# A change to a kernel

A Trainium2 kernel in raw Bass. Each change is traced through the code before it is run; then its result is given, and at the end why.

## The inputs

From the reference program:

~~~python
D_MODEL = 1024
BATCH = 1
SEQ = 128
DEPTH = 2
DEC_BATCH = 1
DEC_SEQ = 2048
PAST_LEN = 256
GRID_W = 64
N_MIXERS = 2
N_ATTN_LAYERS = (DEPTH + 1) // 2
N_MLSTM_LAYERS = DEPTH // 2
HEAD_DIM = 64
N_HEADS = D_MODEL // HEAD_DIM
N_KV_HEADS = N_HEADS // 4
GROUP = N_HEADS // N_KV_HEADS
WINDOW = 128
QBLK = 128
KWIN = QBLK + 2 * WINDOW
ROPE_BASE = 10000.0
ATTN_Q_DIM = N_HEADS * HEAD_DIM
ATTN_KV_DIM = N_KV_HEADS * HEAD_DIM
ATTN_IN_DIM = 2 * ATTN_Q_DIM + 2 * ATTN_KV_DIM
M_HEADS = 8
M_HD = D_MODEL // M_HEADS
M_DIM = M_HEADS * M_HD
M_CHUNK = 64
M_IN_DIM = 5 * M_DIM + 4 * M_HEADS
EPS = 1e-6
kernel_name = 'hybrid_dit_swa_mlstm_step'
_drawn_inputs = setup_inputs
def setup_inputs(seed: int = 0) -> dict:
    key = jax.random.key(seed)
    ks = jax.random.split(key, 24)
    def nrm(k, shape, s):
        return s * jax.random.normal(k, shape, dtype=jnp.float32)
    D = D_MODEL
    i_bias = nrm(ks[19], (N_MLSTM_LAYERS, 2, M_HEADS), 0.1)
    f_bias = 3.0 + nrm(ks[20], (N_MLSTM_LAYERS, 2, M_HEADS), 0.5)
    b_gates = jnp.stack([i_bias[:, 0], f_bias[:, 0], i_bias[:, 1], f_bias[:, 1]], axis=1).reshape(N_MLSTM_LAYERS, 4 * M_HEADS)
    return {
        'x_prompt': nrm(ks[0], (BATCH, SEQ, D), 1.0),
        'x_sample': nrm(ks[1], (DEC_BATCH, DEC_SEQ, D), 1.0),
        'cache_k': nrm(ks[2], (DEC_BATCH, N_ATTN_LAYERS, PAST_LEN, N_KV_HEADS, HEAD_DIM), 1.0),
        'cache_v': nrm(ks[3], (DEC_BATCH, N_ATTN_LAYERS, PAST_LEN, N_KV_HEADS, HEAD_DIM), 1.0),
        'state_C': nrm(ks[4], (DEC_BATCH, N_MLSTM_LAYERS, 2, M_HEADS, M_HD, M_HD), 0.5),
        'state_n': nrm(ks[5], (DEC_BATCH, N_MLSTM_LAYERS, 2, M_HEADS, M_HD), 0.5),
        'state_m': nrm(ks[6], (DEC_BATCH, N_MLSTM_LAYERS, 2, M_HEADS), 0.5),
        'c': nrm(ks[7], (DEC_BATCH, D), 1.0),
        'c_ctx': nrm(ks[8], (D,), 1.0),
        'attn_norm_w': 1.0 + nrm(ks[9], (N_ATTN_LAYERS, D), 0.02),
        'attn_ada_w': nrm(ks[10], (N_ATTN_LAYERS, D, 3 * D), 0.5 * D ** -0.5),
        'attn_ada_b': nrm(ks[11], (N_ATTN_LAYERS, 3 * D), 0.02),
        'attn_w_in': nrm(ks[12], (N_ATTN_LAYERS, D, ATTN_IN_DIM), D ** -0.5),
        'attn_sink': nrm(ks[13], (N_ATTN_LAYERS, N_HEADS), 0.5),
        'attn_w_out': nrm(ks[14], (N_ATTN_LAYERS, ATTN_Q_DIM, D), ATTN_Q_DIM ** -0.5),
        'mlstm_norm_w': 1.0 + nrm(ks[15], (N_MLSTM_LAYERS, D), 0.02),
        'mlstm_ada_w': nrm(ks[16], (N_MLSTM_LAYERS, D, 3 * D), 0.5 * D ** -0.5),
        'mlstm_ada_b': nrm(ks[17], (N_MLSTM_LAYERS, 3 * D), 0.02),
        'mlstm_w_in': nrm(ks[18], (N_MLSTM_LAYERS, D, M_IN_DIM), D ** -0.5),
        'mlstm_b_gates': b_gates,
        'mlstm_w_out': nrm(ks[21], (N_MLSTM_LAYERS, M_DIM, D), M_DIM ** -0.5),
        'final_norm_w': 1.0 + nrm(ks[22], (D,), 0.02),
    }
def setup_inputs(seed=0):
    import zlib
    import numpy as np
    out = dict(_drawn_inputs(seed))
    spreads = {}
    factors = {'state_m': 11.548,
     'attn_norm_w': 2.898,
     'attn_sink': 64.0,
     'final_norm_w': 21.443,
     'cache_k': 8.0,
     'cache_v': 8.0,
     'state_C': 3.294,
     'state_n': 3.922}
    for name, (base, spread) in spreads.items():
        noise = np.random.default_rng([zlib.crc32(name.encode()), seed]).standard_normal(out[name].shape)
        drawn = base * np.exp(spread * noise) if base else spread * noise
        out[name] = __import__('jax').numpy.asarray(drawn.astype(out[name].dtype))
    for name, factor in factors.items():
        out[name] = (out[name] * factor).astype(out[name].dtype)
    return out
~~~

## The kernel

This version passes the check below. Parts that the changes do not touch are left out, as marked.

~~~python
import math
from contextlib import ExitStack
import concourse.bass as bass
from concourse import mybir
F32 = mybir.dt.float32
F32R = mybir.dt.float32r
BF16 = mybir.dt.bfloat16
ALU = mybir.AluOpType
ACT = mybir.ActivationFunctionType
AX = mybir.AxisListType
ds = bass.ds
P = 128
D = 1024
KT = D // P
SAMPLE = 2048
NS = SAMPLE // P
CTX = NS
NT = NS + 1
T = NT * P
PAST = 256
HD = 64
NKV = 4
NHEAD = 16
MH = 8
# ... lines 25 to 27 left out
GROUPS = [(0, 4), (4, 8), (8, 11), (11, 14), (14, 17)]
NG = len(GROUPS)
KLAT = PAST
KREQ = KLAT + SAMPLE
KCOLS = KREQ + P
# ... lines 33 to 52 left out
def at(n):
    return n + 1
class Shelf:
    def __init__(self, nc, base):
        self.nc, self.at = nc, base
# ... lines 58 to 63 left out
def first_stage(E, s_first_lo):
    nc = E.nc
    tiles_only, gate_take, columns, late = (Shelf(nc, E.attn_where + x) for x in (0, 18432, 22528, 32000))
    sem = lambda n: E.semaphore(n)
    s_ident, s_vecrows, s_wmask, s_cond, s_bias = (sem(x) for x in (
        "ident_loaded", "vec_rows_loaded", "window_mask_loaded", "cond_loaded", "bias_rows_loaded"))
    s_raw, s_whi = (sem(x) for x in ("first_w_loaded", "first_w_hi"))
    s_exp, s_silu, s_sel, s_vec, s_vecs = (sem(x) for x in (
        "cond_exp", "cond_silu", "row_sum_selector", "vec_turned", "vec_copied"))
    s_ck, s_ckt, s_ckc, s_cko = (sem(x) for x in ("ck_loaded", "ck_turned", "ck_copied", "ck_stored"))
    s_ada = [sem(f"ada_loaded{j}") for j in range(4)]
    s_prod, s_row, s_gsum, s_grow, s_gst, s_turned, s_mod = (sem(x) for x in (
        "adaln_products", "adaln_rows", "gate_rows_summed", "gate_rows_ready", "gate_rows_stored",
# ... lines 77 to 94 stand in the diff
    rows = [E.arena[:, 7, j * 512:(j + 1) * 512] for j in range(2)]
    gate_rows = [gate_take("gate_rows_biased", [34, D])[:, :],
                 E.arena[0:34, :, :].rearrange("p a n -> p (a n)")[:, 5 * D + 512:6 * D + 512]]
    grow, gbias = [t[0:2, :] for t in gate_rows], [t[32:34, :] for t in gate_rows]
# ... lines 99 to 107 stand in the diff
    cond_of = lambda n: 1 if n == CTX else 0
    is_gate = lambda n: n % 6 >= 4
# ... lines 110 to 116 stand in the diff
        if used_by[n] is not None:
            sp.wait_ge(s_prod, used_by[n] + 1)
        sp.dma_start(ada[n], w[0].rearrange("(p k) m -> p k m", k=KT)[:, :, c * 512:(c + 1) * 512]).then_inc(s_ada[n % 4], 16)
    def load_bias(sp, layer):
        b = E.a["attn_ada_b"] if layer == 0 else E.a["mlstm_ada_b"]
        for r in range(2):
            sp.dma_start(gbias[layer][r:r + 1, :], b[:, 2 * D:3 * D]).then_inc(s_bias, 16)
    def sync(sp, load_sinks):
        for n in range(4):
            load_chunk(sp, n)
# ... lines 127 to 143 stand in the diff
        sp.wait_ge(s_grow, 4)
        sp.dma_start(E.gates_dram[1], grow[1]).then_inc(s_gst, 16)
# ... lines 146 to 167 stand in the diff
            if n == 2:
# ... lines 169 to 171 left out
    def scalar(act):
        with nc.allow_non_contiguous_dma(reason="short vectors"):
            act.dma_start(cnd[:, 0, :], E.a["c"].rearrange("a (p k) -> p (a k)", k=KT)).then_inc(s_cond, 16)
            act.dma_start(cnd[:, 1, :], E.a["c_ctx"].rearrange("(p k) -> p k", k=KT)).then_inc(s_cond, 16)
            act.dma_start(E.ident[:, :], E.a["ident"]).then_inc(s_ident, 16)
            act.dma_start(vecrows[0:8, :], E.a["attn_norm_w"].rearrange("a (k p) -> (a k) p", p=P)).then_inc(s_vecrows, 16)
            act.dma_start(vecrows[8:24, :], E.a["attn_ada_b"][:, 0:2 * D].rearrange("a (k p) -> (a k) p", p=P)).then_inc(s_vecrows, 16)
            act.dma_start(vecrows[24:32, :], E.a["mlstm_norm_w"].rearrange("a (k p) -> (a k) p", p=P)).then_inc(s_vecrows, 16)
# ... lines 180 to 188 stand in the diff
            act.wait_ge(s_x[n % NX], 16 * (n // NX + 1))
            act.activation(junk, xb[n % NX][:, :].rearrange("p (k t) -> p k t", k=KT), ACT.Square, accum_out=ss[:, n:n + 1]).then_inc(s_sq, 1)
            act.wait_ge(s_sq, n + 1)
            act.activation(std[:, n:n + 1], ss[:, n:n + 1], ACT.Sqrt, bias=E.eps[:, 0:1], scale=1.0 / D).then_inc(s_std, 1)
        for n in range(3):
# ... lines 194 to 200 stand in the diff
        for n in range(2):
            act.wait_ge(s_tp, n + 1)
            load(n + NX)
        act.wait_ge(s_mod, 1)
        for n in range(NT):
            act.wait_ge(s_tp, n + 1)
# ... lines 207 to 217 left out
    def vector(dve):
# ... lines 219 to 229 left out
        def reciprocal(n):
            dve.wait_ge(s_std, n + 1)
            dve.reciprocal(rs[:, n:n + 1], std[:, n:n + 1]).then_inc(s_rs, 1)
# ... lines 233 to 240 left out
        def gate_row(n):
            layer = n // 6
            dve.wait_ge(s_gsum, gate_no(n) + 1)
            dve.wait_ge(s_bias, 32 * (layer + 1))
            cols = slice((n % 6 - 4) * 512, (n % 6 - 3) * 512)
            dve.tensor_tensor(grow[layer][:, cols], row_bank(n)[0:2, :], gbias[layer][:, cols], ALU.add).then_inc(s_grow, 1)
# ... lines 247 to 259 left out
        def modulate(n):
# ... lines 261 to 267 left out
            last.then_inc(s_hd, 1)
        def low_part(n):
            dve.wait_ge(s_hi, n + 1)
            dve.tensor_tensor(E.h_lo[:, :, n * P:(n + 1) * P], htmp[n % 2][:, :, :],
                              E.h_hi[:, :, n * P:(n + 1) * P], ALU.subtract).then_inc(s_lo, 1)
        dve.wait_ge(s_vec, 1)
# ... lines 274 to 291 stand in the diff
                low_part(n - 1)
            if n + AHEAD < NT:
                reciprocal(n + AHEAD)
# ... lines 295 to 304 stand in the diff
    def turn_of(pe, n):
        layer, c = n // 6, n % 6
        pe.wait_ge(s_row, n + 1)
        if is_gate(n):
            pe.matmul(row_bank(n)[0:2, :], sel[:, :], rows[n % 2][:, :], start=True, stop=True).then_inc(s_gsum, 1)
            return
        if layer == 1:
            pe.wait_ge(s_mod, 1)
        for b in range(4):
            at0 = ((c % 2) * 4 + b) * 2
            ins = pe.matmul(modps[c // 2][:, at0:at0 + 2], rows[n % 2][:, b * P:(b + 1) * P], sel[:, :],
                            start=True, stop=True)
        ins.then_inc(s_turned, 1)
    def chunk_of(pe, n):
        pe.wait_ge(s_ada[n % 4], 16 * (n // 4 + 1))
        if n >= 5:
            pe.wait_ge(s_row, n)
            if is_gate(n - 1):
                pe.wait_ge(s_grow, gate_no(n - 1) + 1)
        elif n >= 2:
            pe.wait_ge(s_row, n - 1)
        for k in range(KT):
            q = k % 4
            ins = pe.matmul(row_bank(n)[32 * q:32 * q + 32, :], silu[:, k, :], ada[n][:, k, :],
                            start=(k < 4), stop=(k >= 4))
        ins.then_inc(s_prod, 1)
# ... lines 331 to 344 stand in the diff
        pe.transpose(vecps[:, 0:48], vecrows, E.ident[0:48, 0:48]).then_inc(s_vec, 1)
# ... lines 346 to 362 stand in the diff
        turn(2)
        chunk(3)
# ... lines 365 to 379 stand in the diff
    S.s_lo, S.s_ha, S.s_hd, S.s_mod, S.s_grow, S.s_gst = s_lo, s_ha, s_hd, s_mod, s_grow, s_gst
    return S
class Projection:
    def __init__(self, E, ctx, tag, blocks_per_iter, buffers=None):
        nc = E.nc
        self.E, self.B = E, blocks_per_iter
        sb = lambda n, s, d=F32: ctx.enter_context(nc.sbuf_tensor(f"{tag}_{n}", s, d))
        sem = lambda n: E.semaphore(f"{tag}_{n}")
# ... lines 388 to 390 left out
        self.s_hi = sem("w_hi_ready")
        self.s_lo = sem("w_lo_ready")
# ... lines 393 to 410 left out
    def act_hi(self, act, n, loads):
        act.wait_ge(self.s_raw, at(loads * 16))
        for half in range(2):
            if half == 0:
                act.wait_ge(self.s_used, at(n))
            else:
                act.wait_ge(self.s_unit, at(n * NG))
            k = slice(4 * half, 4 * half + 4)
            act.copy(self.hi[:, k, :], self.raw[:, k, :]).then_inc(self.s_hi, 1)
    def dve_lo(self, dve, n, halves=(0, 1)):
        for half in halves:
            dve.wait_ge(self.s_hi, at(n * 2 + half + 1))
            k = slice(4 * half, 4 * half + 4)
            dve.tensor_tensor(self.lo[:, k, :], self.raw[:, k, :], self.hi[:, k, :],
                              ALU.subtract).then_inc(self.s_lo, 1)
# ... lines 426 to 428 left out
        E = self.E
# ... lines 430 to 445 left out
def phase_attn(E):
    nc = E.nc
    SWAP = [(p + 16) % 32 for p in range(32)]
    with ExitStack() as ctx:
        sem = lambda n: E.semaphore(n)
# ... lines 451 to 453 left out
        kT = sb("kT", [P, KCOLS])
# ... lines 455 to 466 left out
        k_hi = sb("k_hi", [P, KREQ], F32R)
# ... lines 468 to 474 left out
        J = Projection(E, ctx, "attn", 5, E.first_w)
        s_cs = [sem(f"rotary_loaded{b}") for b in range(2)]
        s_wo = sem("w_out_loaded")
        s_khi, s_klo, s_qhi, s_qlo = (sem(x) for x in ("keys_hi", "keys_lo", "queries_hi", "queries_lo"))
# ... lines 479 to 483 left out
        (s_S, s_nk, s_nm, s_p, s_pT, s_pTA, s_pTB, s_pv, s_sarg, s_es, s_den, s_rd, s_rs, s_gr, s_og, s_ogst) = (
            sem(x) for x in ("scores", "head_sinks", "neg_max", "probs", "probs_turned", "probsT_first_ready",
                             "probsT_second_ready", "pv_done", "sink_minus_max", "sink_exp", "denominator", "recip_den", "recip_spread",
                             "gate_over_den", "o_gated", "o_stored"))
# ... lines 488 to 492 left out
        E.og_tile = lambda t, j: t[:, :, (NT - 1 - j) * P:(NT - j) * P]
# ... lines 494 to 497 left out
        E.w_order = (1, 2, 0, 3, 4, 5, 6, 7)
# ... lines 499 to 501 left out
        ROPES = 3 * NG
# ... lines 503 to 509 stand in the diff
            return P if b == CTX else 4 * P if b in (0, NS - 1) else 5 * P
        def value_tiles(b):
            if b == CTX:
# ... lines 513 to 523 left out
        def scores_of(w):
            pair = E.PS[:, 2 * (w % 2):2 * (w % 2) + 2, :].rearrange("p a n -> p (a n)")
# ... lines 526 to 531 left out
        def keys_part(i):
            if i == NG:
                return slice(0, PAST)
            t0, wl, wc = lat_ctx(i)
            return slice(KLAT + t0, KLAT + t0 + wl)
# ... lines 537 to 549 left out
        E.count_from_one = count_from_one
        S = first_stage(E, J.s_lo)
        with nc.Block() as block:
            @block.sync
            def _(sp):
                def load_sinks():
                    sp.dma_start(sink[:, :], E.a["attn_sink"].partition_broadcast(P)).then_inc(s_const, 16)
# ... lines 557 to 587 left out
                S.load_chunk(sp, 9)
                S.sync_ropes(sp)
# ... lines 590 to 596 stand in the diff
                        load_weights(kv, 1)
# ... lines 598 to 604 stand in the diff
                        sp.dma_start(kT[:, 0:PAST], E.ckt_dram[:, kv * PAST:(kv + 1) * PAST]).then_inc(s_ckl, 16)
# ... lines 606 to 651 left out
            def _(pool):
# ... lines 653 to 710 left out
                for kv in range(NKV):
                    head(kv, kv == NKV - 1)
            @block.scalar
# ... lines 714 to 723 stand in the diff
                            act.wait_ge(s_release, at(kv * (5 * NG) + NG))
                        ins = act.copy(kT[HD:P, KLAT + t0:KLAT + t0 + wl], kT[0:HD, KLAT + t0:KLAT + t0 + wl])
                        if wc:
                            act.copy(kT[HD:P, KREQ:KREQ + P], kT[0:HD, KREQ:KREQ + P]).then_inc(s_kdup, 1)
                        else:
                            ins.then_inc(s_kdup, 1)
                        if kv == 0:
                            continue
# ... lines 732 to 742 stand in the diff
                        n_lat = min(z, NS) - a
                        src = E.bank[4 + r][:, 0:(z - a) * HD].rearrange("p (t d) -> p t d", d=HD)
                        if n_lat:
                            ins = act.copy(vS[:, VT_LAT + a:VT_LAT + a + n_lat, :], src[:, 0:n_lat, :])
                        if z > NS:
# ... lines 748 to 756 stand in the diff
                        J.act_hi(act, kv * 5 + 2 + 2 * sub, kv * 6 + 4 + 2 * sub)
# ... lines 758 to 810 left out
            def _(dve):
                copy_rows, gate_row, mods = S.vector(dve)
# ... lines 813 to 830 left out
                def head(kv, last):
# ... lines 832 to 835 left out
                    for m, kind in enumerate(kinds):
# ... lines 837 to 886 left out
                        def keys_low(i):
                            c = keys_part(i)
                            dve.wait_ge(s_khi, at(kv * (NG + 1) + i + 1))
                            dve.tensor_tensor(k_lo[:, c], kT[:, c], k_hi[:, c], ALU.subtract).then_inc(s_klo, 1)
# ... lines 891 to 894 left out
                        for g in range(NG):
# ... lines 896 to 902 stand in the diff
                                    dve.wait_ge(s_S, at(kv * (2 * NU)))
                                rope_unit(kv, rope, m, HD, kT, KLAT, KREQ, g)
                                if g == 0:
                                    dve.wait_ge(s_ogst, at(kv * 32))
                                dve.tensor_copy(gT[HD:P, tok], unit_bank(kv, m, g)[HD:P, 0:w]).then_inc(s_release, 1)
                                rope += 1
# ... lines 909 to 919 stand in the diff
                                    dve.wait_ge(s_S, at(kv * (2 * NU) + NU))
                                ins = rope_unit(kv, rope, m, P, qT, 0, CTX * P, g)
                                if lat_ctx(g)[2]:
                                    ins.then_inc(s_release, 1)
                                else:
                                    dve.wait_ge(s_cos, at(kv * ROPES + rope + 1))
                                    dve.sem_inc(s_release, 1)
                                rope += 1
# ... lines 928 to 947 stand in the diff
                                    dve.wait_ge(s_vT, at(kv * 4 + 4))
                                    dve.wait_ge(s_nk, at(kv + 1))
                                    if kv == 0:
                                        dve.wait_ge(S.s_gst, 32)
# ... lines 952 to 990 left out
            def _(pe):
                def unit(kv, m, g, k0=0, k1=KT):
                    sub = m // 2 - 1
                    if k0 > 0 or (kv, m) == (0, 0):
                        pass
# ... lines 996 to 1005 stand in the diff
                        elif g == 0:
                            pe.wait_ge(s_pTA, at(kv * (2 * LONG) + LONG))
                            pe.wait_ge(s_pTB, at(kv * (2 * NT) + NT))
                        elif g == 2 and sub == 0:
                            pe.wait_ge(s_kvo, at(kv * 2 + 2))
                        elif g == 3:
                            pe.wait_ge(s_release, at(kv * NB + NG * m + 1))
                        elif g == 4 and sub == 1:
                            pe.wait_ge(s_og, at(kv * (2 * NT) + NT))
                    elif m != 1 and g < 4:
                        pe.wait_ge(s_nm, at(kv * (2 * NU) + (NU if m == 3 else 0) - (2 if g < 2 and (kv or m) else 0)))
                    else:
                        pe.wait_ge(s_release, at(kv * NB + NG * m + g - 3))
                    J.pe_slices(pe, kv * 5 + m, g, unit_bank(kv, m, g), k0, k1)
# ... lines 1020 to 1033 left out
                def attend(kv, sub, after):
# ... lines 1035 to 1037 left out
                    def scores(b):
# ... lines 1039 to 1047 left out
                        k0, k1 = KLAT + max(b - 1, 0) * P, KLAT + min(b + 2, NS) * P
# ... lines 1049 to 1059 left out
                    def turn(b):
                        pe.wait_ge(s_pTA, at((kv * 2 + sub) * LONG + long_before(b)))
                        pe.wait_ge(s_pTB, at(bbase + b))
                        n = len(value_tiles(b))
                        tiles = [(hh, t) for hh in range(2) for t in range(n)]
                        low, high = tiles, tiles[PAIRED:] + tiles[:PAIRED]
                        pe.wait_ge(s_p, at(base + 2 * b + 2))
                        for i, pair in enumerate(zip(low, high)):
                            if i == PAIRED:
                                pe.wait_ge(s_upper, at((kv * 2 + sub) * LONG + long_before(b + 1)))
                            for half, (hh, t) in enumerate(pair):
                                r = slice(half * HD, half * HD + HD)
                                ins = pe.transpose(turned_half(hh * n + t, half), prob[(2 * b + hh) % 4][r, t * P:(t + 1) * P],
                                                   E.ident[r, r])
                            if n == 5 and i == 1:
                                ins.then_inc(s_upper, 1)
                        ins.then_inc(s_pT, 2)
# ... lines 1077 to 1105 left out
                    for s in range(2, NT + 3):
# ... lines 1107 to 1122 left out
                        if s == 3:
                            pe.wait_ge(s_release, at(kv * NB + NG * m + 5))
# ... lines 1125 to 1128 left out
                        if s < NT + 1:
                            turn(s - 1)
                def first_tiles(k, og, w, start=False):
                    for n in range(2):
# ... lines 1133 to 1166 stand in the diff
                            unit(kv, 0, g)
                    for g in range(NG if kv else 0):
                        unit(kv, 1, g)
# ... lines 1170 to 1185 left out
def first_output(E, L, take):
    nc = E.nc
    sem = lambda n: E.semaphore(f"{n}_out0")
    w_lo = E.w_low
    w_hi = E.w_hi
    xb = [take(f"xb{j}_out0", [P, D]) for j in (1, 0)][::-1]
# ... lines 1192 to 1195 left out
    ss, std, rs, gbias = small[:, 0:2], small[:, 2:4], small[:, 4:6], small[0:4 * MH, 6:7]
# ... lines 1197 to 1207 left out
    s_sq, s_std, s_rs, s_xn, s_tp, s_ha, s_hd, s_hi, s_lo = (sem(x) for x in (
# ... lines 1209 to 1211 left out
    s_x = [sem(f"x_loaded{j}") for j in range(2)]
# ... lines 1213 to 1217 left out
    hbank = [E.bank[4:6], E.bank[6:8]]
# ... lines 1219 to 1237 left out
        with nc.allow_non_contiguous_dma(reason="bias column"):
# ... lines 1239 to 1427 left out
    O.s_y, O.s_nat, O.s_flat, O.s_chunks, O.s_consts, O.s_m0, O.s_causal, O.s_rows, O.s_st, O.s_ha, O.s_hd = (
        s_y, s_nat, s_flat, s_chunks, s_consts, s_m0, s_causal, s_rows, s_st, s_ha, s_hd)
# ... lines 1430 to 1434 left out
class GateTiles:
    def __init__(self, E, nat, shelf):
        self.E = E
        tile = lambda name, shape: shelf(f"gt_{name}", shape)
        sem = lambda n: E.semaphore(f"gt_{n}")
# ... lines 1440 to 1445 left out
        self.entry, self.last, self.nlast = (tile(n, [P, 8]) for n in ("entry", "last", "nlast"))
# ... lines 1447 to 1460 left out
    def act_abs(self, act, s_chunks):
        pair = lambda t: t[:, :].rearrange("p (d t) -> p d t", d=2)
# ... lines 1463 to 1495 left out
    def dve(self, dve, s_consts, s_m0, J):
        E = self.E
# ... lines 1498 to 1503 left out
        pair = lambda t: t[:, :].rearrange("p (d t) -> p d t", d=2)
# ... lines 1505 to 1507 left out
        for n, (rows, G, lf, b, U, R) in enumerate(sets):
# ... lines 1509 to 1512 left out
        for rows, G, lf, b, U, R in sets:
# ... lines 1514 to 1516 left out
        for rows, G, lf, b, U, R in sets:
            dve.tensor_tensor(pair(U), part(G, 0), pair(b), ALU.subtract).then_inc(self.s_U, 1)
        for n, (rows, G, lf, b, U, R) in enumerate(sets):
# ... lines 1520 to 1532 left out
        rows = E.bank[2][0:1, :].rearrange("p (x y c) -> p x y c", x=2, c=NS)
# ... lines 1534 to 1557 left out
        def columns(q, bank):
            for d in range(2):
                src = E.bank[bank][:, d * P:(d + 1) * P].rearrange("p (h c) -> p h c", c=NS)
                dve.tensor_copy(stored(q)[:, d], src).then_inc(self.s_done, 1)
# ... lines 1562 to 1572 left out
        E = self.E
# ... lines 1574 to 1580 left out
    def turn(self, pe, bank, t):
        for d in range(2):
            ins = pe.transpose(self.E.bank[bank][:, d * P:(d + 1) * P], t[:, d * P:(d + 1) * P], self.E.ident[:, :])
        return ins
    def pe_entry(self, pe):
        E = self.E
# ... lines 1587 to 1599 left out
        E = self.E
# ... lines 1601 to 1610 left out
class FinalOutput:
    def __init__(self, E):
        self.E = E
        sem = lambda n: E.semaphore(f"{n}_out1")
# ... lines 1615 to 1623 left out
        self.scaled = [slot(E.h_full, 6 + j) for j in range(2)]
        self.xb = [slot(E.h_hi_full, j) for j in range(3)]
# ... lines 1626 to 1628 left out
        self.ss, self.std, self.rs = (E.h_hi_full[:, 0, 2048 + 2 * j:2050 + 2 * j] for j in range(3))
# ... lines 1630 to 1636 left out
        self.s_x = [sem(f"x_loaded{j}") for j in range(3)]
# ... lines 1638 to 1641 left out
        with self.E.nc.allow_non_contiguous_dma(reason="512-byte rows"):
# ... lines 1643 to 1648 left out
        E = self.E
# ... lines 1650 to 1692 left out
        E = self.E
# ... lines 1694 to 1711 left out
        E = self.E
# ... lines 1713 to 1745 left out
        E = self.E
# ... lines 1747 to 1776 left out
def phase_mlstm(E):
# ... lines 1778 to 1780 left out
    with ExitStack() as ctx:
        fixed = Shelf(nc, E.where)
        sb = lambda n, s, d=F32: fixed(f"m_{n}", s, d)
        sem = lambda n: E.semaphore(f"m_{n}")
        E.causal = sb("causal", [P, 2, P])
        E.cols = sb("gate_columns", [P, MH, NT, 3, 2])
        E.decay = sb("decay_factors", [P, 2, MH, NS])
        weights = sb("w_raw", [P, KT, P]), sb("w_hi", [P, KT, P], F32R), sb("w_lo", [P, KT, P], F32R)
        nat = Shelf(nc, fixed.at)
        kT = sb("kT", [P, T])
# ... lines 1791 to 1805 left out
        J = Projection(E, ctx, "mlstm", 5, weights)
# ... lines 1807 to 1833 left out
        E.count_from_one = count_from_one
# ... lines 1835 to 1839 left out
        with nc.Block() as block:
# ... lines 1841 to 2062 left out
            def _(dve):
# ... lines 2064 to 2069 left out
                def head(h, last):
# ... lines 2071 to 2105 left out
                    for s in range(STEPS):
                        if s < NT:
# ... lines 2108 to 2110 left out
                            S = E.bank[s % 2][:, 0:P].unsqueeze(1).to_broadcast([P, 2, P])
# ... lines 2112 to 2145 left out
            def _(pe):
# ... lines 2147 to 2165 left out
                def head(h, last):
                    def unit(u):
                        if u == 0:
                            pe.wait_ge(s_P, at(h * NT))
                        elif u == 2:
                            pe.wait_ge(s_hm, at(h * NT))
                        elif u == 3 and h == 0:
                            pe.wait_ge(L.s_done, 5)
                        elif 4 <= u < 4 + NA:
                            pe.wait_ge(s_relA, at(h * NA + u - 3))
                        elif u >= 4:
                            pe.wait_ge(s_relD, at(h * NG + u - 3 - NA))
                        J.pe_unit(pe, h * 5 + 1 + u // NG, u % NG, E.bank[u % 4])
# ... lines 2179 to 2270 left out
def build(nc, a, outs):
    E = Env()
    E.nc, E.a = nc, a
    (E.out_prompt, E.out_sample, new_k, new_v, E.new_C, E.new_n, E.new_m) = outs
    E.out_prompt = E.out_prompt[0]
    E.out_sample = E.out_sample[0]
    E.new_k = new_k[0, 0].rearrange("s h d -> s (h d)")
    E.new_v = new_v[0, 0].rearrange("s h d -> s (h d)")
    E.cache_v = a["cache_v"][0, 0].rearrange("(t p) h d -> p t (h d)", p=P)
    E.x_tile = lambda n: a["x_sample"][0, ds(n * P, P), :] if not isinstance(n, int) else a["x_sample"][0, n * P:(n + 1) * P, :]
    dram = lambda n, s: nc.dram_tensor(n, s, F32, kind="Internal").ap()
    E.gates_dram = dram("gate_rows", [2, 2, D])
    E.ckt_dram = dram("cached_keys_turned", [P, NKV * PAST])
    E.recip_dram = dram("reciprocals_by_token", [2 * NKV, 3, 2, 4 * P])
    E.ogT_dram = dram("gated_output", [KT, P, T])
    E.x1_dram = dram("layer0_output", [T, D])
    E.gate_dram = dram("gates_by_token", [4 * MH, SAMPLE])
    E.gate_ctx_dram = dram("gates_by_token_ctx", [4 * MH, P])
    E.rows_lat = dram("gate_rows_mlstm", [MH * NS, 4, P])
    E.rows_ctx = dram("gate_rows_mlstm_ctx", [MH, 4, P])
    with ExitStack() as ctx:
        sb = lambda n, s, d=F32: ctx.enter_context(nc.sbuf_tensor(n, s, d))
        E.s_tick = ctx.enter_context(nc.semaphore("tick"))
        E.s_kept = ctx.enter_context(nc.semaphore("last_attention_output_stored"))
# ... lines 2295 to 2298 left out
        E.semaphore = semaphore
        E.from_one = lambda: list(phase_semaphores)
# ... lines 2301 to 2304 left out
        E.start_at_one = start_at_one
# ... lines 2306 to 2311 left out
        E.PS = ctx.enter_context(nc.psum_tensor("psum", [P, 8, 512], F32))
        E.bank = [E.PS[:, b, :] for b in range(8)]
        E.ident = sb("ident", [P, P])
        E.eps = sb("eps", [P, 1])
        E.one = sb("one", [P, 1])
        E.hscale = sb("hscale", [P, 2, 2, KT])
        E.hshift = sb("hshift", [P, 2, 2, KT])
# ... lines 2319 to 2375 left out
~~~

## The check

Each version is built for the chip and then run in the instruction-level simulator with its race detector on. The run must end, and the outputs must be finite and agree with the reference within bounds. A version can fail by a data race, a semaphore race, a deadlock, NaN or inf, wrong values, a read of memory that it has not written, or a refusal by the build. The simulator fills memory that was never written with NaN and refuses most reads of bytes that still belong to an earlier tile.

## Change 1, to the kernel above

~~~diff
--- before.py
+++ after.py
@@ -77,18 +77,17 @@
         "adaln_turned", "mod_vectors"))
     NX = 4
     s_x = [sem(f"x_loaded{j}") for j in range(NX)]
-    s_sq, s_std, s_rs, s_diag, s_tp, s_ha, s_hd, s_hi, s_lo = (sem(x) for x in (
-        "sum_of_squares", "root_mean_square", "rms_reciprocal", "diagonal_ready", "transposed",
+    s_sq, s_std, s_rs, s_xn, s_tp, s_ha, s_hd, s_hi, s_lo = (sem(x) for x in (
+        "sum_of_squares", "root_mean_square", "rms_reciprocal", "tokens_scaled", "transposed",
         "modulated_act", "modulated_dve", "hi_part", "lo_part"))
     xb = [tiles_only(f"xb{j}", [P, D]) for j in range(4)]
     ss, std, rs = (tiles_only(x, [P, NT]) for x in ("ss", "std", "rs"))
     cnd, cnd_e = (tiles_only(x, [P, 2, KT]) for x in ("cnd", "cnd_e"))
-    diag = [tiles_only(f"diag{j}", [P, P]) for j in range(2)]
     htmp = [columns(f"htmp{j}", [P, KT, P]) for j in range(2)]
     pair = [E.arena[:, 3:7, :].rearrange("p a (b m) -> p (a b) m", m=512), late("ada1", [P, KT, 512])[:, :, :]]
-    unborn = [E.h_full[:, :, x * P:(x + 4) * P] for x in (8, 12)]
-    ada = pair + unborn + [pair[j] for j in (0, 1, 0, 1, 0, 1, 1, 1)]
-    used_by = (None, None, None, None, 0, 1, 4, 5, 6, 7, 9, 10)
+    unborn = [t[:, :, x * P:(x + 4) * P] for t in (E.h_full, E.h_hi_full) for x in (8, 12)]
+    ada = pair + unborn + [pair[j] for j in (0, 1, 0, 1, 1, 1)]
+    used_by = (None, None, None, None, None, None, 0, 1, 6, 7, 9, 10)
     silu = late("silu", [P, KT, 32])
     vecs = late("vecs", [P, 48])
     sel = late("sel", [P, 2])
@@ -99,9 +98,9 @@
     raw, w_hi, w_lo = E.first_w
     vecrows = rows[1][0:48, 0:P]
     junk = E.h_full[:, :, CTX * P:T]
-    ckr = xb[3][:, :].rearrange("p (a h r d) -> p a h r d", a=2, h=NKV, r=2)
-    ckt = E.h_hi_full[:, KT - 1, D:2 * D]
-    modps, vecps = [E.bank[0][:, j * 2 * KT:(j + 1) * 2 * KT] for j in range(2)], E.bank[6]
+    ckr = E.h_full[:, :, CTX * P:T].rearrange("p (a h) (r d) -> p a h r d", a=2, r=2)
+    ckt = E.h_hi_full[:, :, CTX * P:T].rearrange("p (h x) t -> p h x t", x=2)
+    modps, vecps = [E.bank[0][:, 480 + j * 2 * KT:480 + (j + 1) * 2 * KT] for j in range(2)], E.bank[6]
     row_bank = lambda n: E.bank[2 + n % 2] if n < 4 else E.bank[2]
     hbank = [E.bank[4:6], E.bank[6:8]]
     x_src = lambda n: E.a["x_prompt"][0] if n == CTX else E.x_tile(n)
@@ -110,7 +109,7 @@
     gate_no = lambda n: 2 * (n // 6) + n % 6 - 4
     turn_no = lambda n: 4 * (n // 6) + n % 6
     AHEAD = 3
-    CHUNK_BEHIND = {5: 4, 8: 5, 11: 6, 14: 7}
+    CHUNK_BEHIND = {5: 4, 7: 5, 10: 6, 13: 7}
     def load_chunk(sp, n):
         layer, c = n // 6, n % 6
         w = E.a["attn_ada_w"] if layer == 0 else E.a["mlstm_ada_w"]
@@ -127,17 +126,21 @@
         for c0, src in attn_kv_columns(E, 0):
             sp.dma_start(raw[:, :, c0:c0 + HD], src).then_inc(s_raw, 16)
         load_bias(sp, 0)
-        load_sinks()
         load_chunk(sp, 4)
+        for r in range(2):
+            for k in range(2):
+                sp.dma_start(ckr[:, k, :, r, :], E.a["cache_k"][0, 0, k * P:(k + 1) * P]).then_inc(s_ck, 16)
         load_chunk(sp, 5)
-        sp.wait_ge(s_ckc, 1)
-        sp.dma_start(E.ckt_dram, ckt).then_inc(s_cko, 16)
         load_chunk(sp, 6)
         load_chunk(sp, 7)
+        sp.wait_ge(s_ckc, 1)
+        with nc.allow_non_contiguous_dma(reason="512-byte rows"):
+            sp.dma_start(E.ckt_dram.rearrange("p (k t) -> p k t", k=KT), E.h_hi_full[:, :, CTX * P:T]).then_inc(s_cko, 16)
+        load_sinks()
         sp.dma_start(E.wmask[:, :], E.a["window_mask"]).then_inc(s_wmask, 16)
-        load_chunk(sp, 8)
         sp.wait_ge(s_grow, 2)
         sp.dma_start(E.gates_dram[0], grow[0]).then_inc(s_gst, 16)
+        load_chunk(sp, 8)
     def sync_ropes(sp):
         sp.wait_ge(s_prod, 9)
     def sync_last(sp):
@@ -146,22 +149,20 @@
         sp.wait_ge(s_gst, 32)
         sp.wait_ge(s_wmask, 16)
     def gpsimd(pool):
-        def diagonal(n):
+        def scaled(n):
             pool.wait_ge(s_rs, n + 1)
-            if n >= 2:
-                pool.wait_ge(s_tp, n - 1)
             settle(E, pool)
-            pool.tensor_scalar(diag[n % 2][:, :], E.ident[:, :], rs[:, n:n + 1], None, ALU.mult).then_inc(s_diag, 1)
-        pool.wait_ge(s_ident, 16)
-        diagonal(0)
-        diagonal(1)
+            x = xb[n % NX][:, :]
+            pool.tensor_scalar(x, x, rs[:, n:n + 1], None, ALU.mult).then_inc(s_xn, 1)
+        scaled(0)
+        scaled(1)
         E.count_from_one(pool)
         for n in range(NT):
             if n + 2 < NT:
-                diagonal(n + 2)
+                scaled(n + 2)
             pool.wait_ge(s_ha, n + 1)
             pool.wait_ge(s_hd, n + 1)
-            if n == 8:
+            if n == CTX:
                 pool.wait_ge(s_cko, 16)
             settle(E, pool)
             pool.tensor_copy(E.h_hi[:, :, n * P:(n + 1) * P], htmp[n % 2][:, :, :]).then_inc(s_hi, 1)
@@ -180,9 +181,6 @@
             act.dma_start(vecrows[32:48, :], E.a["mlstm_ada_b"][:, 0:2 * D].rearrange("a (k p) -> (a k) p", p=P)).then_inc(s_vecrows, 16)
         act.wait_ge(s_cond, 32)
         act.activation(cnd_e[:, :, :], cnd[:, :, :], ACT.Exp, scale=-1.0).then_inc(s_exp, 1)
-        for r in range(2):
-            for k in range(2):
-                act.dma_start(ckr[:, k, :, r, :], E.a["cache_k"][0, 0, k * P:(k + 1) * P]).then_inc(s_ck, 16)
         def load(n):
             act.dma_start(xb[n % NX][:, :], x_src(n)).then_inc(s_x[n % NX], 16)
         def stats(n):
@@ -194,7 +192,6 @@
             load(n)
         act.wait_ge(s_silu, 2)
         stats(0)
-        act.wait_ge(s_ckt, 2)
         load(3)
         stats(1)
         stats(2)
@@ -274,18 +271,19 @@
         dve.tensor_copy(vecs[:, :], vecps[:, 0:48]).then_inc(s_vecs, 1)
         copy_rows(0)
         copy_rows(1)
-        for h in range(2):
-            dve.wait_ge(s_ckt, h + 1)
-            v = ckt.rearrange("p (h t) -> p h t", h=NKV)[:, :, h * P:(h + 1) * P]
-            ins = dve.tensor_copy(v, E.bank[4 + h][:, :].rearrange("p (h t) -> p h t", h=NKV))
-        ins.then_inc(s_ckc, 1)
-        for n in range(AHEAD):
-            reciprocal(n)
+        reciprocal(0)
+        reciprocal(1)
         copy_rows(2)
+        reciprocal(2)
         copy_rows(3)
         dve.wait_ge(s_vecs, 1)
         mods(0)
         dve.wait_ge(s_mod, 1)
+        def cached_keys():
+            for x in range(2):
+                dve.wait_ge(s_ckt, x + 1)
+                ins = dve.tensor_copy(ckt[:, :, x, :], E.bank[1 + 2 * x][:, :].rearrange("p (h t) -> p h t", h=NKV))
+            ins.then_inc(s_ckc, 1)
         for n in range(NT):
             modulate(n)
             if n >= 1:
@@ -295,10 +293,13 @@
             if n == 3:
                 dve.wait_ge(s_whi, 1)
                 dve.tensor_tensor(w_lo[:, :, :], raw[:, :, :], w_hi[:, :, :], ALU.subtract).then_inc(s_first_lo, 2)
+            if n == 6:
+                gate_row(4)
+                cached_keys()
+            if n == 8:
+                gate_row(5)
             if n + 1 in CHUNK_BEHIND:
                 copy_rows(CHUNK_BEHIND[n + 1])
-            if n in (6, 9):
-                gate_row(CHUNK_BEHIND[n - 1])
         low_part(NT - 1)
         copy_rows(8)
         return copy_rows, gate_row, mods
@@ -331,14 +332,13 @@
     def tensor(pe, first_keys):
         chunk, turn = (lambda n: chunk_of(pe, n)), (lambda n: turn_of(pe, n))
         def transposes(n):
-            pe.wait_ge(s_diag, n + 1)
-            pe.wait_ge(s_x[n % NX], 16 * (n // NX + 1))
+            pe.wait_ge(s_xn, n + 1)
             if n >= 2:
                 pe.wait_ge(s_ha, n - 1)
                 pe.wait_ge(s_hd, n - 1)
             for k in range(KT):
-                last = pe.matmul(hbank[n % 2][k // 4][:, (k % 4) * P:(k % 4 + 1) * P],
-                                 xb[n % NX][:, k * P:(k + 1) * P], diag[n % 2][:, :], start=True, stop=True)
+                last = pe.transpose(hbank[n % 2][k // 4][:, (k % 4) * P:(k % 4 + 1) * P],
+                                    xb[n % NX][:, k * P:(k + 1) * P], E.ident[:, :])
             last.then_inc(s_tp, 1)
         pe.wait_ge(s_ident, 16)
         pe.wait_ge(s_vecrows, 64)
@@ -346,17 +346,10 @@
         pe.wait_ge(s_silu, 5)
         chunk(0)
         chunk(1)
-        pe.wait_ge(s_ck, 64)
-        for t in range(2):
-            for h in range(NKV):
-                ins = pe.transpose(E.bank[4 + t][:, h * P:(h + 1) * P],
-                                   ckr[:, t, h, :, :].rearrange("p r d -> p (r d)"), E.ident[:, :])
-            ins.then_inc(s_ckt, 1)
         pe.wait_ge(s_sel, 1)
         turn(0)
         chunk(2)
         turn(1)
-        pe.wait_ge(s_ckc, 1)
         pe.wait_ge(s_vecs, 1)
         transposes(0)
         transposes(1)
@@ -365,15 +358,23 @@
         turn(3)
         for t in range(2, NT):
             transposes(t)
+            if t - 1 in CHUNK_BEHIND:
+                turn(CHUNK_BEHIND[t - 1])
+            if t == 6:
+                pe.wait_ge(s_ck, 64)
+                pe.wait_ge(s_row, 4)
+                for x in range(2):
+                    for h in range(NKV):
+                        ins = pe.transpose(E.bank[1 + 2 * x][:, h * P:(h + 1) * P],
+                                           ckr[:, x, h, :, :].rearrange("p r d -> p (r d)"), E.ident[:, :])
+                    ins.then_inc(s_ckt, 1)
+            if t == 8:
+                pe.wait_ge(s_ckc, 1)
+            if t >= 8:
+                g, third = divmod(t - 8, 3)
+                first_keys(g, 3 * third, min(3 * third + 3, KT))
             if t in CHUNK_BEHIND:
                 chunk(CHUNK_BEHIND[t])
-            if t - 1 in CHUNK_BEHIND:
-                turn(CHUNK_BEHIND[t - 1])
-            if t == 7:
-                first_keys(0)
-            if t == 12:
-                pe.wait_ge(s_row, 4)
-                first_keys(1)
     S = Env()
     S.sync, S.sync_ropes, S.sync_last, S.load_chunk, S.load_bias = sync, sync_ropes, sync_last, load_chunk, load_bias
     S.gpsimd, S.scalar, S.vector, S.tensor, S.chunk_of, S.turn_of = gpsimd, scalar, vector, tensor, chunk_of, turn_of
@@ -503,7 +504,7 @@
         NB = 5 * NG
         def unit_bank(kv, m, g):
             if kv == 0 and m < 2:
-                return E.bank[((1, 3, 6, 7, 4), (1, 3, 0, 2, 1))[m][g]]
+                return E.bank[((1, 3, 0, 6, 7), (1, 3, 0, 7, 1))[m][g]]
             return E.bank[(4, 5, 7, 4, 6)[g] if kinds[m] == "g" else (0, 2, 1, 3)[(g + (NG if m == 1 else 0)) % 4]]
         kv_columns = lambda kv: attn_kv_columns(E, kv)
         def width(b):
@@ -590,7 +591,6 @@
                 rotary(0, 0, 0)
                 rotary(0, 0, 1)
                 S.load_bias(sp, 1)
-                S.load_chunk(sp, 10)
                 for kv in range(NKV):
                     last = kv == NKV - 1
                     if kv:
@@ -598,7 +598,6 @@
                     for g in range(2, NG):
                         rotary(kv, 0, g)
                     if kv == 0:
-                        S.load_chunk(sp, 11)
                         sp.wait_ge(S.s_gst, 16)
                     sp.wait_ge(s_S, at(kv * (2 * NU)))
                     with nc.allow_non_contiguous_dma(reason="rows of one head"):
@@ -714,10 +713,14 @@
             def _(act):
                 S.scalar(act)
                 act.wait_ge(s_ready, 1)
+                J.act_hi(act, 1, 3)
+                S.load_chunk(act, 10)
                 for kv in range(NKV):
                     for g in range(NG):
-                        if g == 3:
+                        if g == 3 and kv:
                             J.act_hi(act, kv * 5 + 1, kv * 6 + 3)
+                        if g == 3 and kv == 0:
+                            S.load_chunk(act, 11)
                         t0, wl, wc = lat_ctx(g)
                         act.wait_ge(s_rope, at(kv * ROPES + g + 1))
                         if wc:
@@ -732,11 +735,7 @@
                         act.wait_ge(s_kdup, at(kv * NG + g + 1))
                         act.copy(k_hi[:, keys_part(g)], kT[:, keys_part(g)]).then_inc(s_khi, 1)
                     if kv == 0:
-                        act.wait_ge(S.s_grow, 4)
                         act.wait_ge(S.s_gst, 16)
-                        act.wait_ge(s_kdup, at(NG))
-                        for g in range(NG):
-                            act.copy(k_hi[:, keys_part(g)], kT[:, keys_part(g)]).then_inc(s_khi, 1)
                     act.wait_ge(s_pv, at(kv * (2 * NT)))
                     for r, (a, z) in enumerate(VGROUPS):
                         act.wait_ge(s_vT, at(kv * 4 + r + 1))
@@ -748,9 +747,15 @@
                             ins = act.copy(vS[:, VT_REQ:VT_REQ + 1, :], src[:, CTX - a:CTX - a + 1, :])
                         ins.then_inc(s_vS, 1)
                     act.wait_ge(s_kvst, at(kv * 32))
+                    if kv == 0:
+                        act.wait_ge(S.s_grow, 4)
                     act.wait_ge(s_vT, at(kv * 4 + 4))
                     act.copy(kvout[:, 0, :], E.bank[7][:, 0:HD]).then_inc(s_kvo, 1)
                     act.copy(kvout[:, 1, :], E.bank[6][:, 0:HD]).then_inc(s_kvo, 1)
+                    if kv == 0:
+                        act.wait_ge(s_kdup, at(NG))
+                        for g in range(NG):
+                            act.copy(k_hi[:, keys_part(g)], kT[:, keys_part(g)]).then_inc(s_khi, 1)
                     act.wait_ge(s_ckl, at(kv * 16 + 16))
                     act.copy(k_hi[:, keys_part(NG)], kT[:, keys_part(NG)]).then_inc(s_khi, 1)
                     for sub in range(2):
@@ -896,7 +901,7 @@
                             t0, t1 = GROUPS[g]
                             w = (t1 - t0) * P
                             tok = slice(t0 * P, t1 * P)
-                            if g == NG - 1 and kind != "g":
+                            if g == NG - 1 and kind != "g" and (kv or m):
                                 J.dve_lo(dve, kv * 5 + m + 1)
                             if kind == "kv":
                                 if g == 0:
@@ -909,11 +914,12 @@
                                 if g == NG - 1 and kv:
                                     keys_low(0)
                                     keys_low(1)
-                                if kv == 0 and g == 2:
+                                if kv == 0 and g < 2:
+                                    J.dve_lo(dve, 1, (g,))
+                                if kv == 0 and g == 1:
                                     copy_rows(9)
-                                if kv == 0 and g == 3:
+                                if kv == 0 and g == 4:
                                     mods(1)
-                                if kv == 0 and g == 4:
                                     copy_rows(10)
                             elif kind == "q":
                                 if g == 0 and m == 3:
@@ -928,20 +934,15 @@
                                 if m == 1 and g < 3 and kv:
                                     keys_low(2 + g)
                                 if m == 1 and kv == 0:
-                                    if g in (0, 2):
+                                    if g in (1, 3):
                                         gate_row(10 + g // 2)
-                                    if g == 1:
+                                    if g == 2:
                                         copy_rows(11)
-                                    if g == 3:
-                                        keys_low(0)
-                                        keys_low(1)
-                                    if g == 4:
-                                        for i in range(2, NG):
-                                            keys_low(i)
                             else:
                                 if g == 0:
                                     if m == 2:
-                                        keys_low(NG)
+                                        for i in range(0 if kv == 0 else NG, NG + 1):
+                                            keys_low(i)
                                     for i in range(QPARTS):
                                         queries_low(i)
                                 if g == 0 and m == 2:
@@ -996,10 +997,7 @@
                     elif (kv, m) == (0, 1):
                         if g == 2:
                             pe.wait_ge(S.s_mod, 2)
-                        elif g == 3:
-                            pe.wait_ge(S.s_grow, 4)
-                        else:
-                            pe.wait_ge(s_release, at(NG + 1 if g == 4 else g + 1))
+                        pe.wait_ge(s_release, at((1, 2, 3, NG, NG + 1)[g]))
                     elif kinds[m] == "g":
                         if g == 0 and sub == 0:
                             pe.wait_ge(s_vS, at(kv * 3 + 3))
@@ -1133,34 +1131,33 @@
                         for half in range(2):
                             pe.matmul(E.bank[2 * n + half][:, :], og[n][:, k, :], w[:, k, half * 512:half * 512 + 512],
                                       start=start, stop=False)
-                def first_keys(g):
-                    if g == 0:
+                def first_keys(g, k0=0, k1=KT):
+                    if k0 == 0:
                         pe.wait_ge(s_ready, 1)
-                    pe.wait_ge(S.s_lo, GROUPS[g][1])
-                    unit(0, 0, g)
+                        pe.wait_ge(S.s_lo, GROUPS[g][1])
+                    unit(0, 0, g, k0, k1)
                 S.tensor(pe, first_keys)
                 S.chunk_of(pe, 8)
                 pe.wait_ge(S.s_ha, NS)
                 pe.wait_ge(S.s_hd, NS)
-                first_keys(2)
+                first_keys(3)
                 S.turn_of(pe, 8)
                 S.chunk_of(pe, 9)
-                first_keys(3)
+                first_keys(4)
+                unit(0, 1, 0)
                 S.turn_of(pe, 9)
-                pe.wait_ge(S.s_ha, NT)
-                pe.wait_ge(S.s_hd, NT)
-                first_keys(4)
                 S.chunk_of(pe, 10)
-                unit(0, 1, 0)
+                unit(0, 1, 1)
                 S.turn_of(pe, 10)
-                unit(0, 1, 1)
+                unit(0, 1, 2)
                 S.chunk_of(pe, 11)
-                unit(0, 1, 2)
-                S.turn_of(pe, 11)
                 values_turned(0)
                 unit(0, 1, 3)
+                S.turn_of(pe, 11)
+                unit(0, 1, 4)
+                pe.wait_ge(s_release, at(NG + 4))
                 keys_turned(0)
-                unit(0, 1, 4)
+                pe.wait_ge(S.s_grow, 4)
                 for kv in range(NKV):
                     if kv:
                         for g in range(1, NG):
~~~

### Trace

1. The hunks in order.
   - Stage setup: `s_diag` becomes `s_xn` and `diag` is gone. `ada[4]` and `ada[5]` move to `E.h_hi_full` tiles 8..15, with a new `used_by`.
   - Views: `ckr` moves from `xb[3]` to `E.h_full[:, :, CTX * P:T]`. `ckt` moves to `E.h_hi_full` tile 16. `modps` moves to columns 480..511 of bank 0.
   - `CHUNK_BEHIND` becomes {5:4, 7:5, 10:6, 13:7}.
   - SP queue: the cached-key loads come in, and the store, sinks and chunk 8 are reordered.
   - Pool: scales `xb` in place; the `s_cko` wait moves to n == 16.
   - ACT: the cached-key loads and the `s_ckt` wait leave.
   - DVE: `cached_keys()` runs at n == 6 from banks 1 and 3; gate rows 4 and 5 at n = 6 and 8.
   - PE: true transposes, cached-key turns at t == 6, and first keys in thirds from t = 8.
   - Attention phase: unit banks, chunks 10 and 11 on the ACT queue, and orders of `act_hi`, `dve_lo`, `keys_low` and the first head's waits.

2. Chunk slots. `ada` is pair0, pair1, lo8, lo12, hi8, hi12, then pair 0,1,0,1,1,1, which makes 12. `used_by` gives 6 after 0, 7 after 1, 8 after 6, 9 after 7, 10 after 9, 11 after 10. Each names the previous holder of the same slot, and `load_chunk` waits `s_prod` for `used_by[n] + 1`. This closes.

3. Can Pool write `h_hi` tile 8 while chunk 4 or 5 is still read from `h_hi_full` tiles 8..15? Pool at n = 8 waits `s_ha` and `s_hd` for 9. These follow the modulation of tile 8, which needs `s_tp` 9 from `transposes(8)`. PE issues chunk 4 at t = 5 and chunk 5 at t = 7, both before `transposes(8)`. The Trainium skill states that matmuls start and complete in program order. Closed.

4. In-place scaling. `stats(n)` reads `xb[n % 4]` with Square, then `s_sq`, Sqrt, `s_std`, the reciprocal and `s_rs` lead to Pool's `pool.wait_ge(s_rs, n + 1)`. So the read precedes the overwrite. PE waits `s_xn` n+1. Reload of a slot, such as `load(n + NX)`, is preceded by `act.wait_ge(s_tp, n + 1)`. For n = 3 the slot is new, because `ckr` left `xb[3]`, so removing the `s_ckt` wait costs nothing there.

5. The new home of `ckr`. Who else writes `E.h_full[:, :, CTX * P:T]`? The context line directly above it is unchanged: `junk = E.h_full[:, :, CTX * P:T]`. It is the same tensor, the same 8 rows of 128 columns, the same bytes. `stats(n)` writes it: `act.activation(junk, xb[n % NX]..., ACT.Square, accum_out=ss[:, n:n + 1])`, for every n.

6. Is the DMA ordered against those writes? SP issues chunks 0 to 3, the first weights, the bias, chunk 4, whose `used_by[4]` is None, and then the four `ckr` DMAs. No printed wait stands in front of them. ACT runs `stats(0)`, `stats(1)` and `stats(2)` behind `s_silu` 2 and `s_x`. Neither refers to `s_ck`, and SP does not look at `s_sq`. So ACT's 1024 fp32 values per partition and the DMA's write to the same bytes are unordered.

7. Could the schedule save it by waiting on a later condition? PE reads `ckr` at t == 6 behind `s_ck` 64 and `s_row` 4 only. By then `transposes(6)` has required `s_xn` 7, hence `s_rs` 7, so `stats(0..6)` are finished. DVE has `reciprocal(n + AHEAD)`, so stats run ahead of the modulation. `stats(7)` to `stats(9)` write `junk` with nothing waiting for `s_ckt`, the signal that PE has finished reading. Even if the loads landed early, the squares would overwrite the keys. In the old code `ckr` was `xb[3]` and `act.wait_ge(s_ckt, 2)` stood before its reload; that wait is gone and nothing like it guards `junk`.

8. The `ckt` side. DVE writes `h_hi_full` tile 16 at n == 6 after `s_ckt`, SP stores it after `s_ckc` 1, and Pool waits `s_cko` 16 before tile 16. The view `(h x) t` with x = 2 gives row 2h + x, and the DRAM view `(k t)` puts it at (2h + x)·128, which is head h, half x. The layout agrees.

9. Deadlock check. SP waits `s_ckc` after chunks 6 and 7, which need `s_prod` 1 and 2. The cached-key turn at t == 6 needs `s_row` 4, given by `copy_rows(3)` before the DVE loop. `gate_row(4)` at n == 6 needs turn 4 at t = 6, issued ahead of the cached-key turn. `gate_row(5)` at n == 8 has turn 5 at t = 8. Chunk 8 needs `s_grow` 2 and `s_prod` 7, with chunk 6 issued at t = 10. No cycle shows.

10. Bank 0 now holds both `modps` at 480..511 and `unit_bank(0, 0, 2)`, 384 columns wide. `first_keys(2)` runs over t = 14..16. Turn 7 comes at t = 14 before its first third, so its `start=True` clears no open group. Turn 9 writes bank 0 after `s_row` 10, which `copy_rows(9)` gives at g == 1, while DVE goes on to rope g == 2 out of bank 0. The Trainium skill calls two engines in one bank and quadrant a collision even at disjoint columns. The rope lines are left out, but this is a second possible conflict, later in the run.

11. Weighing. The `junk` and `ckr` overlap stands on printed lines, holds on every schedule and comes early, at the first stats or cached-key loads. The bank 0 question comes later. Spoiled cached keys would also give wrong values, but the race detector should report the unordered accesses first. The forecast is a data race in SBUF on tile 16 of `E.h_full`.

Verdict before the run: it fails with a data race (chance of passing: 4 in 100).

### Result

The version failed with a semaphore race.

~~~text
SemaphoreRace: PE (I-8075) waits for semaphore $172 ada_loaded0 >= 16, which can be met by SP (I-90) (incremented it to 16) and also by SP (I-98) (incremented it to 32): on hardware the wait may pass after either.
~~~

## Trying a fix

SP I-90 is chunk 0's load, which brings `ada_loaded0` to 16; SP I-98 is chunk 4's, which brings it to 32, and PE I-8075 is chunk 0's wait. Both use `s_ada[n % 4]`. The change set `used_by[4]` and `used_by[5]` to None, so neither load waits on `s_prod`. Chunks 6 and 7 slip likewise: they wait for `s_prod` 1 and 2, while chunks 2 and 3 may still be awaited. Six slots are in flight and each chunk is awaited by its own count, so six semaphores are needed. Then chunks 6 to 11 each wait for a product after their semaphore's previous wait; extra waits would forfeit the early loads. Separately, steps 5 to 7 hold: `ckr` and `junk` overlap. Tile 7 of `E.h_full` is free until `low_part(7)`, behind `s_ckt`.

~~~diff
--- before.py
+++ after.py
@@ -72,5 +72,5 @@
         "cond_exp", "cond_silu", "row_sum_selector", "vec_turned", "vec_copied"))
     s_ck, s_ckt, s_ckc, s_cko = (sem(x) for x in ("ck_loaded", "ck_turned", "ck_copied", "ck_stored"))
-    s_ada = [sem(f"ada_loaded{j}") for j in range(4)]
+    s_ada = [sem(f"ada_loaded{j}") for j in range(6)]
     s_prod, s_row, s_gsum, s_grow, s_gst, s_turned, s_mod = (sem(x) for x in (
         "adaln_products", "adaln_rows", "gate_rows_summed", "gate_rows_ready", "gate_rows_stored",
@@ -99,5 +99,5 @@
     vecrows = rows[1][0:48, 0:P]
     junk = E.h_full[:, :, CTX * P:T]
-    ckr = E.h_full[:, :, CTX * P:T].rearrange("p (a h) (r d) -> p a h r d", a=2, r=2)
+    ckr = E.h_full[:, :, 7 * P:8 * P].rearrange("p (a h) (r d) -> p a h r d", a=2, r=2)
     ckt = E.h_hi_full[:, :, CTX * P:T].rearrange("p (h x) t -> p h x t", x=2)
     modps, vecps = [E.bank[0][:, 480 + j * 2 * KT:480 + (j + 1) * 2 * KT] for j in range(2)], E.bank[6]
@@ -116,5 +116,5 @@
         if used_by[n] is not None:
             sp.wait_ge(s_prod, used_by[n] + 1)
-        sp.dma_start(ada[n], w[0].rearrange("(p k) m -> p k m", k=KT)[:, :, c * 512:(c + 1) * 512]).then_inc(s_ada[n % 4], 16)
+        sp.dma_start(ada[n], w[0].rearrange("(p k) m -> p k m", k=KT)[:, :, c * 512:(c + 1) * 512]).then_inc(s_ada[n % 6], 16)
     def load_bias(sp, layer):
         b = E.a["attn_ada_b"] if layer == 0 else E.a["mlstm_ada_b"]
@@ -318,5 +318,5 @@
         ins.then_inc(s_turned, 1)
     def chunk_of(pe, n):
-        pe.wait_ge(s_ada[n % 4], 16 * (n // 4 + 1))
+        pe.wait_ge(s_ada[n % 6], 16 * (n // 6 + 1))
         if n >= 5:
             pe.wait_ge(s_row, n)
~~~

Chunks 0 to 5 now have a semaphore each, and every second use follows the first use's product. The cached keys no longer share bytes with the squares: DVE waits for `s_ckt` at n == 6 and likely overwrites tile 7 only in `low_part(7)` at n == 8. New risks are two more semaphores and an unprinted early user of tile 7. Turn 9 beside the rope in bank 0, or a first-head order in left-out lines, may still fail. A pass is likelier than not. Chance of passing: 69 in 100.

The patched version failed with a data race.

~~~text
PsumBankConflict: PSUM bank conflict (core 0): DVE READ(psum) and the earlier PE WRITE(psum) both use PSUM bank 0, partitions 0-31, and nothing orders them: the earlier instruction is PE instruction #403 and engine DVE is only synchronized with PE instructions through #375. Two engines may not access one 2048-byte PSUM bank within the same 32-partition quadrant at the same time, reads included and whether or not their bytes overlap (here partitions 0-127 on PE and 0-63 on DVE): the bank is one single-ported RAM per partition and the hardware does not arbitrate. On trn2 the NEFF runs to completion and NRT reports TRAINIUM_NC_ERROR_TYPE_PSUM_COLLISION (NRT_EXEC_COMPLETED_WITH_ERR, code 1004), a colliding read can return corrupted data and a colliding Activation or DVE write is mostly dropped; measured for every pairing of a PE write, an Activation read or write and a DVE read or write in one block, clean across quadrants and across banks. Order the two with a semaphore wait, or put them on different banks. (neuron-cc's scheduler fences such pairs, in a pass concourse does not run; Tile
~~~

### A second try, on top of the first

The first fault is gone; this one, which it hid, is step 10's second conflict. The DVE read on partitions 0-63 is likely the key rope of g == 2: the change puts `unit_bank(0, 0, 2)` in bank 0. The PE write on 0-127 is `turn_of(pe, 9)`, whose four matmuls fill `modps` there. DVE knows PE through #375, likely the end of `first_keys(4)`, learnt through `dve_lo` and `act_hi`; if `unit(0, 1, 0)` takes 24 matmuls, turn 9 ends at #403. Turn 9 waits for `s_row` 10 only, and the change moved `copy_rows(9)` from g == 2 to g == 1, ahead of that rope. A repair must order turn 9 after the rope: `s_release` at(3), which `unit(0, 1, 2)` already uses for bank 0. Turn 8 precedes chunk 9, so DVE's rope follows it.

~~~diff
--- before.py
+++ after.py
@@ -1146,4 +1146,5 @@
                 first_keys(4)
                 unit(0, 1, 0)
+                pe.wait_ge(s_release, at(3))
                 S.turn_of(pe, 9)
                 S.chunk_of(pe, 10)
~~~

DVE raises `s_release` for g == 2 after its last read of bank 0, so turn 9 cannot meet it. DVE reaches that point from units issued earlier, and `mods(1)`, which needs turn 9, comes only at g == 4, so no cycle shows. `unit(0, 1, 2)` already waits for `s_mod` 2 before rewriting bank 0. The rotary loads and the rope's own waits are left out. A further bank conflict or order fault in the first head remains possible; a pass is likelier. Chance of passing: 77 in 100.

The patched version passed the check.

The runs bear out the six semaphores and the new wait as a cure, in the simulator and not on a chip; turn 9 no longer overlaps the g == 2 rope. No run tested the `ckr` move alone, and tile 7 being free was a guess at left-out lines, in which the passing run found no conflict. The count to #403 stays a guess. Turn 9 does not wait for "`s_row` 10 only": `pe.wait_ge(s_mod, 1)` stands too. Nor is the release after DVE's "last read of bank 0": `unit(0, 1, 2)` is read there later. And a repair need not order turn 9 after the rope, as the second try says it must: the message also allows different banks.

## Why change 1 failed

An increment that a wait does not count is safe if ordered after that wait, or after the increments it counted. Before the change, `used_by[4]` was 0, so `s_prod` 1 gave the first order.

Two engines in one PSUM bank and quadrant need an order even on disjoint columns, as the message states. Before, group 2's keys were in bank 6 and `modps` in bank 0.

A chip can be harmed by the first fault. The Trainium skill's DMA page says that two DMAs in flight on one semaphore can fill the count with early engine completions, so PE could read chunk 0 before it has fully landed.

The trace in hindsight. Step 2 missed the first fault. Its slots are right, but it checked `used_by` as a list of buffer slots and ended "This closes", as if the wait guarded only the slot. The index `n % 4` still had period four. Both lines were printed, and step 6 even noted that `used_by[4]` is None. Step 9 tested these waits only for deadlock.

Step 10 named the bank 0 conflict and the turn that causes it, and the second run reported it. Step 11 was right to place it later, but left it as a question although the printed waits of turn 9 do not follow the g == 2 rope.

The overlap of `junk` and `ckr` in steps 5 to 7 stands on the printed lines, but no run reports it: the first try moved `ckr` before the check could reach it. Step 11 ranked it first without comparing it with the semaphore, and its forecast that the detector would report that data race first was wrong. The patched version has neither the overlap nor the bank conflict.

To carry over. When a change gives DMA loads fresh buffers and drops or weakens their reuse wait, check whether they still share a completion semaphore with an earlier load: the wait may have been all that kept two increments from meeting one threshold.
